# A change to a kernel

A Trainium2 kernel in raw Bass. Each change is traced through the code before it is run; then its result is given, and at the end why.

## The inputs

From the reference program:

~~~python
D_MODEL = 1024
BATCH = 1
SEQ = 2048
DEPTH = 2
DEC_BATCH = 1
DEC_SEQ = 64
PAST_LEN = 2048
CHUNK = 64
HEAD_DIM = 64
QBLK = 128
BRANCH_W = D_MODEL // 2
H_A = BRANCH_W // HEAD_DIM
A_BACK_CHUNKS = 8
A_WINDOW = A_BACK_CHUNKS * CHUNK
A_REL_CLIP = 128
H_B = BRANCH_W // HEAD_DIM
FORGET_BIAS_INIT = 4.0
H_C = BRANCH_W // HEAD_DIM
KV_C = max(1, H_C // 4)
C_WINDOW = 128
C_BACK_CHUNKS = C_WINDOW // CHUNK
H_D = BRANCH_W // HEAD_DIM
H_IDX = 4
D_IDX = 64
TOPK_MAX = 256
NUM_BUCKETS = 32
T5_MAX_DISTANCE = 128
NORM_EPS = 1e-6
NEG_INF = -1e30
N_AB = DEPTH - DEPTH // 2
N_CD = DEPTH // 2
D_A = H_A * HEAD_DIM
D_B = H_B * HEAD_DIM
D_C = H_C * HEAD_DIM
D_D = H_D * HEAD_DIM
D_MIX = D_A + D_B
AB_SIZES = (D_A, D_A, D_A, D_A, D_B, D_B, D_B, D_B, H_B)
CD_SIZES = (D_C, KV_C * HEAD_DIM, KV_C * HEAD_DIM, D_C, D_D, HEAD_DIM, HEAD_DIM, H_IDX * D_IDX, D_IDX, H_IDX, D_D)
P_AB = sum(AB_SIZES)
P_CD = sum(CD_SIZES)
kernel_name = 'hybrid_chunk_stream_encoder_step'
~~~

The reference program's inputs, by name, type and shape:

~~~text
x_prompt: float32 [1, 2048, 1024]
x_sample: float32 [1, 64, 1024]
cache_a_k: float32 [1, 1, 512, 8, 64]
cache_a_v: float32 [1, 1, 512, 8, 64]
cache_b_k: float32 [1, 1, 2048, 8, 64]
cache_b_v: float32 [1, 1, 2048, 8, 64]
cache_b_logf: float32 [1, 1, 2048, 8]
cache_c_k: float32 [1, 1, 128, 2, 64]
cache_c_v: float32 [1, 1, 128, 2, 64]
cache_d_k: float32 [1, 1, 2048, 64]
cache_d_v: float32 [1, 1, 2048, 64]
cache_d_idx: float32 [1, 1, 2048, 64]
norm_g: float32 [2, 1024]
w_in_ab: float32 [1, 1024, 4104]
b_forget: float32 [1, 8]
a_rel_table: float32 [1, 257, 8]
w_out_ab: float32 [1, 1024, 1024]
w_in_cd: float32 [1, 1024, 2756]
sinks_c: float32 [1, 8]
w_out_cd: float32 [1, 1024, 1024]
t5_table: float32 [32, 16]
final_g: float32 [1024]
~~~

## The kernel

This version passes the check below. Parts that the changes do not touch are left out, as marked.

~~~python
import numpy as np
import concourse.bass as bass
from concourse import mybir
from contextlib import ExitStack
F32 = mybir.dt.float32
BF16 = mybir.dt.bfloat16
F32R = mybir.dt.float32r
I32 = mybir.dt.int32
ALU = mybir.AluOpType
ACT = mybir.ActivationFunctionType
AX = mybir.AxisListType
P = 128
D = 1024
KT = D // P
SEQ = 2048
NB = SEQ // P + 1
LAST = NB - 1
ROWS = NB * P
HD = 64
# ... lines 20 to 29 left out
QG2_UNITS = 2 * TUNITS + 2 * NB
# ... lines 31 to 35 left out
SEL_BLOCKS = [*range(FIRST_SEL + 1, NB - N_SIGN + 1), FIRST_SEL, *range(NB - N_SIGN + 1, NB)]
# ... lines 37 to 51 left out
def allocate(nc, stack, prefix):
# ... lines 53 to 59 left out
    def ps(name, shape=(P, BANK), dt=F32):
        return stack.enter_context(nc.psum_tensor(f"{prefix}_{name}", list(shape), dt))
    def sem(name):
        sems.append(nc.alloc_semaphore(f"{prefix}_{name}"))
        return sems[-1]
    return sb, ps, sem
class BiasTiles:
# ... lines 67 to 130 left out
    def keep(self, dve, n):
# ... lines 132 to 137 left out
        elif k == 1:
# ... lines 139 to 142 left out
def first_norm(nc, d, h_hi, h_lo):
    with ExitStack() as st:
        sb, ps, sem = allocate(nc, st, "norm1")
# ... lines 146 to 150 left out
        ss = sb("ss", [P, NB])
        var = sb("var", [P, NB])
        expo = sb("expo", [P, 1])
        rstd = sb("rstd", [P, NB])
        g = sb("g", [P, KT])
        ident = sb("ident", [P, P])
        pT = [ps(f"pT{k}") for k in range(4)]
        consts, squared, varied, rooted, scaled, fixed, turned, kept, rounded, split = (sem(n) for n in (
            "consts", "squared", "varied", "rooted", "scaled", "fixed", "turned", "kept", "rounded", "split"))
# ... lines 160 to 164 left out
        assert pieces_behind(NB - 1).stop == len(tiles.pieces)
        with nc.Block() as block:
            @block.sync
            def _(sp):
                tiles.load(sp)
                sp.dma_start(g[:], d.g1).then_inc(consts, 16)
                sp.dma_start(ident[:], d.ident).then_inc(consts, 16)
                tiles.move(sp)
            @block.scalar
            def _(act):
# ... lines 175 to 187 left out
                for b in range(NB):
                    if b + 1 < NB:
# ... lines 190 to 192 left out
                    if b + NX < NB:
                        load(b + NX)
            @block.gpsimd
            def _(pool):
                nc.gpsimd.memset(expo[:], -0.5).then_inc(fixed, 1)
                pool.wait_ge(fixed, 1)
                for b in range(NB):
# ... lines 200 to 202 left out
                    nc.gpsimd.tensor_tensor(x[b % NX][:], x[b % NX][:], rstd[:, b:b + 1].broadcast_to([P, D]), ALU.mult
                                            ).then_inc(scaled, 1)
            @block.tensor
            def _(pe):
                pe.wait_ge(consts, 32)
                for b in range(NB):
                    pe.wait_ge(scaled, b + 1)
                    for q in range(G):
# ... lines 211 to 213 left out
                        for k in range(CHUNK_TILES):
                            f = (q * CHUNK_TILES + k) * P
                            last = nc.tensor.transpose(pT[u % 4][:, k * P:(k + 1) * P], x[b % NX][:, f:f + P], ident[:])
# ... lines 217 to 220 left out
            def _(dve):
                def variance(b):
                    dve.wait_ge(squared, b + 1)
                    nc.vector.tensor_scalar(var[:, b:b + 1], ss[:, b:b + 1], 1.0 / D, EPS, ALU.mult, ALU.add
# ... lines 225 to 233 left out
                for b in range(NB):
                    if b + 1 < NB:
# ... lines 236 to 238 left out
                    for q in range(G):
# ... lines 240 to 242 left out
                        nc.vector.tensor_tensor(h[b % 2][:, ks, :],
                                                pT[u % 4][:].rearrange("p (k n) -> p k n", k=CHUNK_TILES),
                                                g[:, ks].unsqueeze(2).broadcast_to([P, CHUNK_TILES, P]),
                                                ALU.mult).then_inc(kept, 1)
# ... lines 247 to 250 left out
                leave(NB - 1)
def group_units(kind):
    if kind == "T":
        return [(c, r) for c in range(HALF // P) for r in range(RC)]
    return [(0, b) for b in range(NB)]
def project(nc, sems, hT, W, pA, stage, passes, groups, w_view, dests):
    w_in, w_free, mm, ev, stored, passed_sp = sems
    units = [(j, n, c, r) for j, (kind, _) in enumerate(groups) for n, (c, r) in enumerate(group_units(kind))]
# ... lines 259 to 313 left out
def project_semaphores(sem, banks=2):
# ... lines 315 to 317 left out
def project_ab(nc, d, h_hi, h_lo):
    GW = BANK // 2
    PASSES, GROUPS = 2, 4 * HALF // GW
    with ExitStack() as st:
        sb, ps, sem = allocate(nc, st, "ab")
# ... lines 323 to 344 left out
        units = []
        for j in range(GROUPS):
            mine = [(c, r) for c in range(GW // P) for r in range(RC)] if j < GROUPS // 2 else [(0, b) for b in range(NB)]
# ... lines 348 to 399 left out
        with nc.Block() as block:
# ... lines 401 to 479 left out
            def _(dve):
# ... lines 481 to 489 left out
                nc.vector.scalar_tensor_tensor(az[:], z[:], -1.0, z[:], ALU.mult, ALU.max).then_inc(chain, 1)
# ... lines 491 to 500 left out
HEADS = 8
# ... lines 502 to 504 left out
class KeyPlan:
    def __init__(self, caches):
        self.kinds = [kind for kind in "AB" for _ in range(HEADS)]
        self.n_cache = [caches[kind] for kind in self.kinds]
        self.units = []
        self.maxima, self.max_of = [], []
        self.chunks, self.chunks_of = [], []
        for h, (kind, n_cache) in enumerate(zip(self.kinds, self.n_cache)):
            for first in range(0, NB, GROUP):
                blocks = list(range(first, min(first + GROUP, LAST))) if first < LAST else [LAST]
                u = len(self.units)
                self.units.append((h, blocks))
                begin = len(self.maxima)
# ... lines 518 to 523 left out
                self.max_of.append(range(begin, len(self.maxima)))
                begin = len(self.chunks)
                if first == LAST:
                    pieces = [(t, 0, 1) for t in (range(n_cache, -1, -1) if kind == "A" else range(n_cache + 1))]
                elif kind == "B":
                    pieces = [(t, max(0, t - first), GROUP - max(0, t - first)) for t in range(first + GROUP)]
                elif first == 0:
# ... lines 531 to 541 left out
                self.chunks_of.append(range(begin, len(self.chunks)))
# ... lines 543 to 547 left out
        AHEAD = 5
        due = [mine[0] - AHEAD for mine in self.chunks_of]
        self.early = [u for u in range(len(self.units)) if due[u] <= 0]
        self.max_at = [[] for _ in range(NT)]
        self.rows_at = [[] for _ in range(NT)]
        for u in range(len(self.early), len(self.units)):
            begin = max(due[u - 1], 0)
            steps = due[u] - begin
            mine = list(self.max_of[u])
            for s in range(steps):
                self.max_at[begin + s] += mine[len(mine) * s // steps:len(mine) * (s + 1) // steps]
            self.rows_at[due[u] + 1].append(u)
# ... lines 560 to 563 left out
        for u, mine in enumerate(self.chunks_of):
            self.turn_at[mine[-1] + 2].append(u)
        order = [("bias", 0, x) for x in range(2)]
        for n, u in enumerate(self.early):
            order += list(self.max_of[u])
            if n:
                order.append(("row", u - 1))
        order.append(("row", self.early[-1]))
# ... lines 572 to 592 left out
def attention_by_keys(nc, d, caches, q_src, k_src, v_src, ck_src, cv_src, out_dst):
    plan = KeyPlan(caches)
    NH, kinds, n_cache, WIDEST = 2 * HEADS, plan.kinds, plan.n_cache, max(caches.values())
# ... lines 596 to 598 left out
    AUX = HD + 4
    VW = HD + 1
    with ExitStack() as st:
        sb, ps, sem = allocate(nc, st, "attAB")
        pair = range(2)
        ident = sb("ident", [P, P])
# ... lines 605 to 612 left out
        q_b = [sb(f"q_b{j}", [AUX, ROWS], F32R) for j in pair]
        k_a = [sb(f"k_a{j}", [P, ROWS], F32R) for j in pair]
        k_b = [sb(f"k_b{j}", [AUX, ROWS], F32R) for j in pair]
        c_a = [sb(f"c_a{j}", [P, WIDEST * P], F32R) for j in pair]
        c_b = [sb(f"c_b{j}", [AUX, WIDEST * P], F32R) for j in pair]
        v = [sb(f"v{j}", [P, NB, VW]) for j in pair]
        v_c = [sb(f"v_c{j}", [P, WIDEST, VW]) for j in pair]
        only_q = sb("only_q", [AUX, 1])
        shown = sb("shown", [AUX, 1])
        ident_r = sb("ident_r", [P, P], F32R)
# ... lines 623 to 627 left out
        o_t = [sb(f"o_t{k}", [VW, BANK]) for k in pair]
        rs = [sb(f"rs{k}", [P, GROUP, 1]) for k in pair]
        o = [sb(f"o{k}", [P, NB, PAIR]) for k in pair]
# ... lines 631 to 637 left out
        (consts, fixed, ident_kept, rounded, copied, q_split, k_split, scored, s_free, negated, shifted, t_done, exped, valued, o_kept,
         turned, inverted, o_out, o_stored) = (sem(n) for n in (
            "consts", "fixed", "ident_kept", "rounded", "q_copied", "q_split", "k_split", "scored", "s_free", "negated", "shifted", "t_done",
            "exped", "valued", "o_kept", "turned", "inverted", "o_out", "o_stored"))
# ... lines 642 to 650 stand in the diff
            m = ITEMS * h + n
            if n == 2:
                sp.wait_ge(k_split, 2 * h + 1)
            elif n == 1 and h:
                sp.wait_ge(k_split, 2 * h)
            elif h:
                sp.wait_ge(q_split, h)
            src = (k_src, q_src, ck_src)[n](h)
            for half in (slice(0, HD), slice(HD, P)):
                if n == 2:
                    dst = raw[m % 2][half, 0:n_cache[h] * P]
                else:
                    dst = raw[m % 2][half, :].rearrange("p (r c) -> p r c", c=BANK)
                sp.dma_start(dst, src).then_inc(raw_in[m % 2], 16)
        def forget_loads(sp, h):
# ... lines 666 to 668 left out
            for dst, src in ((k_b[j][FORGET:AUX, 0:SEQ], d.nf[0, :, g, 0:SEQ]),
                             (k_b[j][FORGET:AUX, SEQ:ROWS], d.nf[1, :, g, SEQ:ROWS]),
                             (c_b[j][FORGET:AUX, :], d.nf[1, :, g, 0:SEQ])):
# ... lines 672 to 678 left out
        def value_loads(pool, h):
# ... lines 680 to 685 left out
            pool.dma_start(v_c[j][:, 0:n_cache[h], 0:HD], cv_src(h)).then_inc(v_in[j], 16)
# ... lines 687 to 689 left out
        def round_item(act, h, n):
            j, m = h % 2, ITEMS * h + n
            act.wait_ge(raw_in[m % 2], 32 * (m // 2 + 1))
            if h >= 2:
                act.wait_ge(valued, plan.last_of_head[h - 2] + 1)
            hi, w, scale = ((k_a, ROWS, 1.0), (q_a, ROWS, HD ** -0.5), (c_a, n_cache[h] * P, 1.0))[n]
# ... lines 696 to 701 stand in the diff
            dve.wait_ge(copied, h + 1)
            nc.vector.scalar_tensor_tensor(q_a[j][HD:P, :], raw[m % 2][HD:P, 0:ROWS], HD ** -0.5,
                                           q_a[j][HD:P, :].bitcast(F32), ALU.mult, ALU.subtract).then_inc(q_split, 1)
        def split_keys(pool, h, n):
            j, m = h % 2, ITEMS * h + n
            pool.wait_ge(rounded, m + 1)
            hi, lo, w = ((k_a, k_b, ROWS), None, (c_a, c_b, n_cache[h] * P))[n]
# ... lines 709 to 712 left out
        def bank_free(pe, g):
            if g >= 2:
# ... lines 715 to 717 left out
                elif last[0] == "row":
                    pe.wait_ge(row_kept, last[1] + 1)
                else:
                    pe.wait_ge(bias_kept, 2 * last[1] + last[2] + 1)
        with nc.Block() as block:
# ... lines 723 to 733 stand in the diff
                        if n == 1 and kinds[h] == "B":
                            forget_loads(sp, h)
                    if h % 2 == 1 and h >= 3:
                        store(sp, h // 2 - 1)
# ... lines 738 to 758 left out
            def _(pe):
                def operands(h, b, t):
                    j = h % 2
                    if b < LAST or t == n_cache[h]:
                        k0 = t if b < LAST else LAST
                        return k_a[j], k_b[j], slice(k0 * P, (k0 + 1) * P)
                    return c_a[j], c_b[j], slice(t * P, (t + 1) * P)
                def maximum(m):
                    u, i, _, a, n = plan.maxima[m]
                    h, blocks = plan.units[u]
                    j, b, g = h % 2, blocks[i], plan.use[m]
# ... lines 770 to 775 stand in the diff
                            pe.wait_ge(forget_in[j], 16 * 3 * ((h - HEADS) // 2 + 1))
                    if b == LAST and a == 0:
                        pe.wait_ge(k_split, 2 * h + 2)
                    bank_free(pe, g)
                    tiles = b + 1 if b < LAST else n_cache[h] + 1
                    rows = slice(b * P, (b + 1) * P)
                    if b < LAST:
                        parts = [(0, k_a[j], k_b[j], a, n)]
                    else:
                        old = min(n, n_cache[h] - a)
                        parts = [(0, c_a[j], c_b[j], a, old)] if old > 0 else []
                        if a + n > n_cache[h]:
                            parts.append((n - 1, k_a[j], k_b[j], LAST, 1))
                    diagonal = kinds[h] == "B" and a + n == tiles
                    for x, (at, hi, lo, k0, w) in enumerate(parts):
                        out, ks = p_s[g % 2][:, at * P:(at + w) * P], slice(k0 * P, (k0 + w) * P)
                        nc.tensor.matmul(out, q_a[j][:, rows], hi[:, ks], start=(x == 0), stop=False)
                        done = nc.tensor.matmul(out, q_b[j][:, rows], lo[:, ks], start=False,
# ... lines 794 to 797 left out
                def shift_row(u):
# ... lines 799 to 801 left out
                    for i in range(len(blocks)):
                        done = nc.tensor.matmul(p_s[g % 2][0:FORGET, i * P:(i + 1) * P], shift[u % 2][:, i, :], ident_r[:],
                                                start=(i == 0), stop=(i + 1 == len(blocks)))
                    done.then_inc(row_turned, 1)
                def turn_bias(h):
                    j = h % 2
                    pe.wait_ge(bias_in[j], 16 * (h // 2 + 1))
                    for x, offsets in enumerate((range(0, 4), range(4, 5))):
                        g = plan.use["bias", h, x]
                        bank_free(pe, g)
                        for n, o in enumerate(offsets):
                            done = nc.tensor.transpose(p_s[g % 2][:, n * P:(n + 1) * P],
                                                       bias[j][:, (BAND - o) * P:(BAND - o + 1) * P], ident[:])
                        done.then_inc(bias_turned, 1)
                def scores(c):
# ... lines 817 to 819 left out
                    if c == plan.chunks_of[u][0]:
# ... lines 821 to 823 left out
                    for x, (t, i0, n, at) in enumerate(pieces):
# ... lines 825 to 829 left out
                        done = nc.tensor.matmul(out, lo[:, ks], q_b[j][:, cols], start=False,
# ... lines 831 to 835 left out
                def values(c):
# ... lines 837 to 839 left out
                    if c == plan.chunks_of[u][0] and u >= 2:
# ... lines 841 to 844 left out
                    for x, (t, i0, n, at) in enumerate(pieces):
                        if blocks[0] < LAST:
                            left = v[j][:, t, :]
                        else:
                            left = v_c[j][:, t, :] if t < n_cache[h] else v[j][:, LAST, :]
                        end = c == plan.chunks_of[u][-1] and x + 1 == len(pieces)
                        done = nc.tensor.matmul(p_o[u % 2][0:VW, i0 * P:(i0 + n) * P], left, pt[c % NPT][:, at * P:(at + n) * P],
                                                start=(c == plan.chunks_of[u][0] and x == 0), stop=end)
                    done.then_inc(valued, 1)
                def turn(u):
                    pe.wait_ge(o_kept, u + 1)
                    if u >= 1:
                        pe.wait_ge(o_out, u)
                    for i in range(len(plan.units[u][1])):
# ... lines 859 to 867 stand in the diff
                    if n:
                        shift_row(u - 1)
                shift_row(plan.early[-1])
                scores(0)
                scores(1)
                for c in range(NT):
# ... lines 874 to 879 left out
                    for h in plan.bias_at[c]:
                        turn_bias(h)
# ... lines 882 to 887 left out
            def _(act):
# ... lines 889 to 895 left out
                def keep_row(u):
# ... lines 897 to 900 left out
                    nc.scalar.activation(q_b[h % 2][SHIFT:FORGET, blocks[0] * P:blocks[0] * P + w],
                                         p_s[g % 2][SHIFT:FORGET, 0:w], ACT.Copy).then_inc(row_kept, 1)
                def keep(u):
                    w = len(plan.units[u][1]) * P
                    act.wait_ge(valued, plan.chunks_of[u][-1] + 1)
# ... lines 906 to 911 stand in the diff
                    keep_row(u)
                for c in range(NT):
                    exponent(c)
                    for u in plan.rows_at[c]:
# ... lines 916 to 922 left out
            def _(dve):
# ... lines 924 to 941 left out
                def negate(u):
# ... lines 943 to 947 left out
                                            ).then_inc(negated, 1)
                    dve.wait_ge(negated, 2 * u + 1)
                    if u >= 2:
                        dve.wait_ge(row_turned, u - 1)
# ... lines 952 to 957 stand in the diff
                        g = plan.use["bias", h, x]
                        if h >= 2:
                            dve.wait_ge(bias_laid, h - 1)
                        dve.wait_ge(bias_turned, 2 * h + x + 1)
# ... lines 962 to 973 left out
                def output(u):
# ... lines 975 to 978 left out
                    nc.vector.reciprocal(rs[u % 2][:, 0:n, :], view[:, 0:n, HD:VW]).then_inc(inverted, 1)
                    dve.wait_ge(inverted, u + 1)
                    if u % (2 * NU // NH) == 0 and p >= 2:
                        dve.wait_ge(o_stored, 16 * (p - 1))
# ... lines 983 to 1008 stand in the diff
                    for m in plan.max_of[u]:
                        reduce(m)
                    negate(u)
                add_bias(0)
                add_bias(1)
# ... lines 1014 to 1019 stand in the diff
                            negate(plan.maxima[m][0])
                    for h in plan.bias_at[c]:
                        keep_bias(h)
                    for u in plan.turn_at[c]:
                        output(u)
                    if c in places and places[c][1] == 1:
# ... lines 1026 to 1032 stand in the diff
        self.n_cache = n_cache
        self.block = BLOCK_ORDER if kind == "D" else list(range(NB))
        self.units = [(p, x) for p in range(NB) for x in range(2)]
        self.parts, self.parts_of = [], []
        self.fills, self.fills_of = [], []
        self.chunks, self.chunks_of = [], []
        for u, (p, x) in enumerate(self.units):
# ... lines 1040 to 1043 left out
            cuts = list(range(first, near, CHUNK_TILES)) + [near, end]
# ... lines 1045 to 1047 left out
            begin, fill = len(self.parts), len(self.fills)
# ... lines 1049 to 1056 left out
            self.parts_of.append(range(begin, len(self.parts)))
            self.fills_of.append(range(fill, len(self.fills)))
            begin = len(self.chunks)
            self.chunks += [(u, t) for t in range(first, end)]
            self.chunks_of.append(range(begin, len(self.chunks)))
        self.by_dve = [t >= self.chunks[self.chunks_of[u][-1]][1] - 1 or t % 2 == 1 for u, t in self.chunks]
        self.biased = [sum(self.by_dve[:c + 1]) for c in range(len(self.chunks))]
        self.tiles = [b + 1 if b < LAST else n_cache + 1 for b in self.block]
# ... lines 1065 to 1071 stand in the diff
        self.blocks_at = [[] for _ in range(NT)]
        self.split_at = [[] for _ in range(NT)]
        self.near_at = [[] for _ in range(NT)]
        turns = lambda b: range(-(-self.tiles[b] // CHUNK_TILES)) if kind == "D" else range(0)
        self.early_blocks = sorted({self.units[u][0] for u in self.early})
        late = [f for u in range(len(self.early), len(self.units)) for f in self.fills_of[u]]
        step = NT
        first_fill = {}
        for f in reversed(late):
            u = self.fills[f][0]
            step = min(step, due[u] - 1)
            while step > 0 and len(self.fills_at[step]) == MOST:
                step -= 1
            self.fills_at[step].insert(0, f)
            first_fill[u] = step
        for u in range(len(self.early), len(self.units)):
            self.rows_at[due[u] + 2].append(u)
# ... lines 1089 to 1095 stand in the diff
                if p not in self.early_blocks:
                    ready = max(min(due[max(u - 3, 0)], first_fill[u] - 3), 0)
                    if p >= NQ:
                        ready = max(ready, self.chunks_of[2 * (p - NQ) + 1][-1] - 2)
                    self.blocks_at[ready].append(p)
                    self.split_at[max(min(ready + 2, first_fill[u] - 1), ready)].append(p)
                    self.near_at[due[u]].append(p)
        self.turn_at = [[] for _ in range(NT + 2)]
        for u, mine in enumerate(self.chunks_of):
            self.turn_at[mine[-1] + 2].append(u)
        order = [("mask", b, k) for b in self.early_blocks for k in turns(b)]
        for n, u in enumerate(self.early):
# ... lines 1108 to 1110 left out
        order.append(("row", self.early[-1]))
# ... lines 1112 to 1116 left out
        self.masks_before = [sum(len(turns(x)) for x in range(b)) for b in range(NB + 1)]
        self.last_part = [self.fills[f][1][-1] for f in range(len(self.fills))]
def attention_by_blocks(nc, d, kind, q_first, key_srcs, out_dst):
# ... lines 1120 to 1122 left out
    NK = {"C": 2, "D": 1}[kind]
    SHIFT = HD
    AUX = HD + 2
    VW = HD + 1
    NRAW, NPT, NST, NMASK, NES = 4, 4, 3, 3, 8
    with ExitStack() as st:
        sb, ps, sem = allocate(nc, st, "att" + kind)
        pair, kvs = range(2), range(NK)
        ident = sb("ident", [P, P])
        ident_r = sb("ident_r", [P, P], F32R)
        raw = [sb(f"raw{k}", [P, RC * BANK]) for k in pair]
        k_a = [sb(f"k_a{g}", [P, ROWS], F32R) for g in kvs]
        k_b = [sb(f"k_b{g}", [AUX, ROWS], F32R) for g in kvs]
        c_a = [sb(f"c_a{g}", [P, n_cache * P], F32R) for g in kvs]
        c_b = [sb(f"c_b{g}", [AUX, n_cache * P], F32R) for g in kvs]
        v = [sb(f"v{g}", [P, NB, VW]) for g in kvs]
        v_c = [sb(f"v_c{g}", [P, n_cache, VW]) for g in kvs]
        q_raw = [sb(f"q_raw{k}", [P, HEADS, P]) for k in range(NRAW)]
        q_a = [sb(f"q_a{k}", [P, HEADS, P], F32R) for k in range(NQ)]
        q_b = [sb(f"q_b{k}", [AUX, HEADS, P], F32R) for k in range(NQ)]
        only_q = sb("only_q", [AUX, 1])
# ... lines 1144 to 1150 left out
        shift = [sb(f"shift{k}", [P, GROUP, AUX], F32R) for k in pair]
        o_t = [sb(f"o_t{k}", [VW, BANK]) for k in pair]
# ... lines 1153 to 1169 left out
        (consts, fixed, ident_kept, bias_turned, bias_kept, key_rounded, key_split, v_in, q_rounded, q_copied, q_split,
         mask_turned, mask_kept, near_q, near_k, scored, part_done, negated, shifted, row_turned, row_kept, t_done, t_biased,
         exped, valued, o_kept, turned, inverted, o_out, sink_less, sink_out, sinks_set) = (sem(n) for n in (
            "consts", "fixed", "ident_kept", "bias_turned", "bias_kept", "key_rounded", "key_split", "v_in", "q_rounded",
# ... lines 1174 to 1181 left out
        FIXED = 4 * NK + 2 + 2
        items = [(g, n) for g in kvs for n in range(2)]
        chunks_of_block = lambda b: range(plan.chunks_of[2 * b][0], plan.chunks_of[2 * b + 1][-1] + 1)
        group = lambda x: x if kind == "C" else 0
        off = lambda b: 0 if plan.tiles[b] > 1 else 1
        def key_loads(sp, m):
            g, n = items[m]
            if m >= 2:
                sp.wait_ge(key_split, m - 1)
            own, cached = key_srcs(g)[0:2]
            for half in (slice(0, HD), slice(HD, P)):
                if n == 1:
                    sp.dma_start(raw[m % 2][half, 0:n_cache * P], cached).then_inc(raw_in[m % 2], 16)
                else:
                    sp.dma_start(raw[m % 2][half, :].rearrange("p (r c) -> p r c", c=BANK), own).then_inc(raw_in[m % 2], 16)
        def query_loads(sp, b):
            c = plan.block[b]
            if b >= NRAW:
                sp.wait_ge(q_split, b - NRAW + 1)
            for half in (slice(0, HD), slice(HD, P)):
                for odd in range(2):
                    src = d.qg2[q_first:q_first + TUNITS].rearrange("(c r) p n -> r p c n", r=RC)[
                        c // CHUNK_TILES, odd * HD:(odd + 1) * HD, :, c % CHUNK_TILES * P:(c % CHUNK_TILES + 1) * P]
                    dst = q_raw[b % NRAW][half].rearrange("p (c o) n -> p c o n", o=2)[:, :, odd, :]
                    sp.dma_start(dst, src).then_inc(q_in[b % NRAW], 16)
# ... lines 1207 to 1218 left out
        def value_loads(pool, g):
# ... lines 1220 to 1222 left out
            pool.dma_start(v_c[g][:, :, 0:HD], cached).then_inc(v_in, 16)
        def bank_free(pe, g):
            if g >= 3:
# ... lines 1226 to 1228 left out
                elif last[0] == "row":
                    pe.wait_ge(row_kept, last[1] + 1)
                else:
                    pe.wait_ge(mask_kept, plan.masks_before[last[1]] + last[2] + 1)
        with nc.Block() as block:
# ... lines 1234 to 1250 stand in the diff
                    query_loads(sp, b)
                for b in range(2, NB):
                    if b + NRAW - 3 < NB:
                        query_loads(sp, b + NRAW - 3)
                    if kind == "D" and b + 1 < NB:
# ... lines 1256 to 1258 left out
                for b in range(NB - 3, NB):
# ... lines 1260 to 1263 left out
            def _(pool):
                def prepare(b):
                    s = b % NQ
                    pool.wait_ge(q_rounded, b + 1)
                    nc.gpsimd.tensor_scalar(q_b[s][:], q_a[s][0:AUX].bitcast(F32), only_q[:, 0:1], None, ALU.mult
# ... lines 1269 to 1288 left out
                pool.wait_ge(fixed, FIXED)
# ... lines 1290 to 1305 left out
                if kind == "C":
                    for u in plan.early:
# ... lines 1308 to 1318 left out
            def _(pe):
                def operands(x, p, t):
                    g, b = group(x), plan.block[p]
                    if b < LAST or t == n_cache:
                        k0 = t if b < LAST else LAST
                        return k_a[g], k_b[g], k0
                    return c_a[g], c_b[g], t
                def turn_bias():
                    for n in range(4):
                        bank = (p_t + p_o)[n]
                        for y in range(4):
                            h = n % 2 * 4 + y
                            col = (1 - n // 2) * P
                            done = nc.tensor.transpose(bank[:, y * P:(y + 1) * P], bias[:, h, col:col + P], ident[:])
                        done.then_inc(bias_turned, 1)
# ... lines 1334 to 1343 left out
                def fill(f):
# ... lines 1345 to 1361 left out
                    for y, (i, a, n, at) in enumerate(runs):
# ... lines 1363 to 1366 left out
                        done = nc.tensor.matmul(out, q_b[s][:, h, :], lo[:, ks], start=False, stop=(y + 1 == len(runs)))
                    done.then_inc(scored, 1)
                def shift_row(u):
# ... lines 1370 to 1372 left out
                    for i in range(GROUP):
                        done = nc.tensor.matmul(p_s[g % 3][0:AUX, i * P:(i + 1) * P], shift[u % 2][:, i, :], ident_r[:],
                                                start=(i == 0), stop=(i + 1 == GROUP))
                    done.then_inc(row_turned, 1)
                def scores(c):
# ... lines 1378 to 1380 left out
                    if c == plan.chunks_of[u][0]:
# ... lines 1382 to 1384 left out
                    elif c >= 2:
# ... lines 1386 to 1390 left out
                    done = nc.tensor.matmul(out, lo[:, ks], q_b[s][:, hs, :], start=False, stop=plan.by_dve[c])
# ... lines 1392 to 1396 left out
                def values(c):
                    u, t = plan.chunks[c]
                    b, x = plan.units[u]
                    first, last = plan.chunks_of[u][0], plan.chunks_of[u][-1]
# ... lines 1401 to 1408 left out
                    else:
                        left = v_c[g][:, t, :] if t < n_cache else v[g][:, LAST, :]
                    nc.tensor.matmul(p_o[u % 2][0:VW, :], left, pt[c % NPT][:], start=(c == first), stop=(c == last)
                                     ).then_inc(valued, 1)
                def turn(u):
# ... lines 1414 to 1416 left out
                    for i in range(GROUP):
                        done = nc.tensor.transpose(p_x[:, i * P:i * P + VW], o_t[u % 2][:, i * P:(i + 1) * P], ident[0:VW, 0:VW])
                    done.then_inc(turned, 1)
                pe.wait_ge(consts, N_CONST)
                pe.wait_ge(fixed, FIXED)
                pe.wait_ge(ident_kept, 1)
                turn_bias()
# ... lines 1424 to 1426 left out
                for n, u in enumerate(plan.early):
# ... lines 1428 to 1431 left out
                shift_row(plan.early[-1])
# ... lines 1433 to 1450 left out
            def _(act):
# ... lines 1452 to 1469 left out
                def keep_row(u):
# ... lines 1471 to 1473 left out
                    nc.scalar.activation(q_b[b % NQ][SHIFT:AUX, x * GROUP:(x + 1) * GROUP, :],
                                         p_s[g % 3][SHIFT:AUX, :].rearrange("p (h n) -> p h n", n=P), ACT.Copy).then_inc(row_kept, 1)
# ... lines 1476 to 1487 left out
                    src = s_t[plan.biased[c] % NST] if plan.by_dve[c] else p_t[c % 2]
                    nc.scalar.activation(pt[c % NPT][:], src[:], ACT.Exp).then_inc(exped, 1)
                def keep(u):
                    act.wait_ge(valued, plan.chunks_of[u][-1] + 1)
# ... lines 1492 to 1497 stand in the diff
                    round_queries(b)
                for m in range(1, len(items)):
                    round_keys(m)
# ... lines 1501 to 1503 left out
                for u in plan.early:
# ... lines 1505 to 1521 left out
            def _(dve):
                def split_keys(m):
                    g, n = items[m]
                    hi, lo, w = ((k_a, k_b, ROWS), (c_a, c_b, n_cache * P))[n]
# ... lines 1526 to 1528 left out
                def split_queries(b):
                    s = b % NQ
                    dve.wait_ge(q_copied, b + 1)
                    nc.vector.scalar_tensor_tensor(q_a[s][HD:P], q_raw[b % NRAW][HD:P], HD ** -0.5, q_a[s][HD:P].bitcast(F32),
                                                   ALU.mult, ALU.subtract).then_inc(q_split, 1)
# ... lines 1534 to 1539 left out
                def reduce(f):
# ... lines 1541 to 1544 left out
                    for m in parts:
# ... lines 1546 to 1551 left out
                        elif is_near:
# ... lines 1553 to 1576 left out
                def add_bias(c):
# ... lines 1578 to 1586 left out
                    elif n < 2:
# ... lines 1588 to 1594 left out
                def output(u):
# ... lines 1596 to 1598 left out
                    sums = view[:, :, HD:VW]
# ... lines 1600 to 1608 left out
                    nc.vector.tensor_tensor(o[b % 2][:, x * GROUP * HD:(x + 1) * GROUP * HD].rearrange("p (h c) -> p h c", c=HD),
                                            view[:, :, 0:HD], rs[u % 2][:].broadcast_to([P, GROUP, HD]), ALU.mult).then_inc(o_out, 1)
                for g in kvs:
                    for tile, first in ((k_b, HD), (c_b, HD)):
                        nc.vector.memset(tile[g][first:AUX, :].bitcast(F32), 1.0).then_inc(fixed, 1)
                    nc.vector.memset(v[g][:, :, HD:VW], 1.0).then_inc(fixed, 1)
                    nc.vector.memset(v_c[g][:, :, HD:VW], 1.0).then_inc(fixed, 1)
# ... lines 1616 to 1618 left out
                nc.vector.memset(only_q[HD:AUX, :], 0.0).then_inc(fixed, 1)
                dve.wait_ge(fixed, FIXED)
                dve.wait_ge(consts, N_CONST)
                nc.vector.tensor_copy(ident_r[:], ident[:]).then_inc(ident_kept, 1)
# ... lines 1623 to 1632 left out
                for u in plan.early:
# ... lines 1634 to 1653 left out
def mix_out(nc, d, tag, o_dram, gate_of, w_dram, x_dram, g_dram, hT, rows_dram):
    final = hT is None
    with ExitStack() as st:
        sb, ps, sem = allocate(nc, st, tag)
        W_hi, W_lo = sb("W_hi", [P, KT, D], F32R), sb("W_lo", [P, KT, D], F32R)
        ident = sb("ident", [P, P])
        g = sb("g", [P, D] if final else [P, KT])
        expo = sb("expo", [P, 1])
        pair = range(2)
# ... lines 1663 to 1679 left out
        consts, fixed, passed_sp = sem("consts"), sem("fixed"), sem("passed_sp")
# ... lines 1681 to 1711 left out
        with nc.Block() as block:
            @block.sync
            def _(sp):
                sp.dma_start(ident[:], d.ident).then_inc(consts, 16)
# ... lines 1716 to 1776 left out
            def _(pool):
                nc.gpsimd.memset(expo[:], -0.5).then_inc(fixed, 1)
                pool.wait_ge(fixed, 1)
                def gate(n, s):
                    pool.wait_ge(sig[s], n + 1)
                    pool.wait_ge(rows_in[s], n * 48 + 48)
                    nc.gpsimd.tensor_tensor(gt[s][:], gt[s][:], sg[s][:], ALU.mult).then_inc(gated[s], 1)
                    pool.wait_ge(gated[s], n + 1)
                    nc.gpsimd.tensor_tensor(o[s][:], o[s][:], gt[s][:], ALU.mult).then_inc(mixed[s], 1)
# ... lines 1786 to 1796 left out
            def _(pe):
                pe.wait_ge(consts, 32)
                def lead(n, s):
# ... lines 1800 to 1802 left out
                    for q in range(G):
                        for k in range(CHUNK_TILES):
                            f = (q * CHUNK_TILES + k) * P
                            last = nc.tensor.transpose(pM[q][:, k * P:(k + 1) * P], o[s][:, f:f + P], ident[:])
# ... lines 1807 to 1819 left out
                def turn_normed(n, s):
# ... lines 1821 to 1823 left out
                    for q in range(G):
                        for k in range(CHUNK_TILES):
                            f = (q * CHUNK_TILES + k) * P
                            last = nc.tensor.transpose(pH[q][:, k * P:(k + 1) * P], xn[s][:, f:f + P], ident[:])
# ... lines 1828 to 1836 left out
            def _(dve):
# ... lines 1838 to 1848 left out
                def keep_normed(n, s):
                    for q in range(G):
                        dve.wait_ge(h_turned[s], n * G + q + 1)
                        ks = slice(q * CHUNK_TILES, (q + 1) * CHUNK_TILES)
                        nc.vector.tensor_tensor(hT[:, ks, bass.ds((n * 2 + s) * P, P)],
                                                pH[q][:].rearrange("p (k n) -> p k n", k=CHUNK_TILES),
                                                g[:, ks].unsqueeze(2).broadcast_to([P, CHUNK_TILES, P]),
                                                ALU.mult).then_inc(h_kept[s], 1)
                def trail(n, s):
# ... lines 1858 to 1864 left out
                    nc.vector.tensor_scalar(var[s][:], ss[s][:], 1.0 / D, EPS, ALU.mult, ALU.add).then_inc(varied[s], 1)
                    if final:
                        dve.wait_ge(normed[s], n + 1)
                        nc.vector.tensor_tensor(xn[s][:], xn[s][:], g[:], ALU.mult).then_inc(h_kept[s], 1)
                    elif not is_first(n, s):
# ... lines 1870 to 1875 left out
        sb, ps, sem = allocate(nc, st, "ix")
# ... lines 1877 to 1893 left out
def index_scores(nc, d, sc):
    with ExitStack() as st:
        sb, ps, sem = allocate(nc, st, "is")
        wi = sb("wi", [P, NB, NIDX])
# ... lines 1898 to 1909 left out
        units = []
# ... lines 1911 to 1922 left out
        with nc.Block() as block:
# ... lines 1924 to 1991 left out
            def _(dve):
# ... lines 1993 to 2007 left out
                for u, (n, h, a, w, end) in enumerate(units):
# ... lines 2009 to 2017 left out
                    if h == 0:
                        nc.vector.tensor_scalar(dst, rl[u % 3][:, 0:w * P], weight, None, ALU.mult).then_inc(summed, 1)
                    else:
                        dve.wait_ge(summed, place[(n, h - 1, a)] + 1)
                        nc.vector.scalar_tensor_tensor(dst, rl[u % 3][:, 0:w * P], weight, dst, ALU.mult, ALU.add
# ... lines 2023 to 2027 left out
def top_k(nc, d, sc, sem, sb):
# ... lines 2029 to 2046 left out
    fixed, equal, ranked, roomed, gated, greater, chosen, outed, sent = (sem(n) for n in (
        "fixed", "equal", "ranked", "roomed", "gated", "greater", "chosen", "outed", "sent"))
# ... lines 2049 to 2106 left out
    def masks(dve):
# ... lines 2108 to 2120 left out
        for k in range(N_SIGN):
# ... lines 2122 to 2124 left out
            nc.vector.tensor_scalar(junk[0][:, 0:w], sc[n][:], T[:, n:n + 1], -LOWEST, ALU.is_le, ALU.mult
# ... lines 2126 to 2141 left out
        nc.vector.tensor_scalar(left[:], kept[:], -1.0, TOPK + 0.5, ALU.mult, ALU.add).then_inc(fixed, 1)
# ... lines 2143 to 2149 left out
        for n, w in enumerate(widths):
# ... lines 2151 to 2163 left out
            nc.vector.tensor_tensor(gate[:, 0:w], junk[n % 2][:, 0:w], gate[:, 0:w], ALU.mult).then_inc(chosen, 1)
# ... lines 2165 to 2184 left out
        sb, ps, sem = allocate(nc, st, "cd")
# ... lines 2186 to 2276 left out
def encoder_step(nc, d):
# ... lines 2278 to 2314 left out
    gates2 = [d.qg2[2 * TUNITS + g * NB:2 * TUNITS + (g + 1) * NB].rearrange("b p c -> (b p) c") for g in range(2)]
    mix_out(nc, d, "mix2", d.o2, gates2, d.w_out_cd, d.x1, d.g3.broadcast_to([P, D]), None, d.y)
def kernel(**inputs):
# ... lines 2318 to 2365 left out
    give("ident", _np.eye(P, dtype=_np.float32))
# ... lines 2367 to 2389 left out
    scratch("select", (NB, P, ROWS), BF16)
# ... lines 2391 to 2419 left out
~~~

## The check

Each version is built for the chip and then run in the instruction-level simulator with its race detector on. The run must end, and the outputs must be finite and agree with the reference within bounds. A version can fail by a data race, a semaphore race, a deadlock, NaN or inf, wrong values, a read of memory that it has not written, or a refusal by the build. The simulator fills memory that was never written with NaN and refuses most reads of bytes that still belong to an earlier tile. The race detector takes semaphore waits and drains, with what follows from them, as order. Queue order serves between TensorE's matmuls and transposes, except in the row-tile case below; on another engine it does not order a compute instruction's write after an earlier compute instruction's read, whatever the distance. It also counts as data races, when nothing orders them, two engines on one PSUM bank and 32-partition quadrant, reads included; two matmuls from different row tiles of one tiling mode into one bank and quadrant; and two Pool instructions in which different Q7 cores both read or both write the same 16 partitions, the cores being counted from each operand's start partition. A wait on an engine's compute instruction covers its earlier compute instructions. Most reads of SBUF or PSUM bytes last written under another tensor's name are refused, padding included.

## Change 1, to the kernel above

~~~diff
--- before.py
+++ after.py
@@ -642,9 +642,10 @@
         row_turned, row_kept, bias_turned, bias_kept, bias_laid, t_biased = (sem(n) for n in (
             "row_turned", "row_kept", "bias_turned", "bias_kept", "bias_laid", "t_biased"))
         bias_in = [sem(f"bias_in{k}") for k in pair]
-        ident_in = sem("ident_in")
+        ident_in, second_fixed = sem("ident_in"), sem("second_fixed")
         ITEMS = 3
-        FIXED = 2 * 5 + 2 + 2 + 4
+        FIXED = 5 + 2 + 2 + 2
+        SECOND = 5 + 2
         span = lambda h: plan.last_of_head[h] + 1 - plan.first_of_head[h]
         places = {plan.first_of_head[h] + span(h) * (1 + 2 * n) // 9: (h + 1, n) for h in range(NH - 1) for n in range(ITEMS)}
         def item_loads(sp, h, n):
@@ -696,6 +697,10 @@
             nc.scalar.activation(hi[j][:, 0:w], raw[m % 2][:, 0:w], ACT.Copy, scale=scale).then_inc(rounded, 1)
         def split_queries(dve, h):
             j, m = h % 2, ITEMS * h + 1
+            if h == 0:
+                dve.wait_ge(fixed, FIXED)
+            if h == 1:
+                dve.wait_ge(second_fixed, SECOND)
             dve.wait_ge(rounded, m + 1)
             nc.vector.tensor_scalar(q_b[j][0:FORGET, :], q_a[j][0:FORGET, :].bitcast(F32), only_q[0:FORGET, 0:1], None,
                                     ALU.mult).then_inc(copied, 1)
@@ -723,11 +728,13 @@
             @block.sync
             def _(sp):
                 sp.dma_start(ident[:], d.ident).then_inc(ident_in, 16)
+                item_loads(sp, 0, 0)
                 for h in range(NH):
                     if kinds[h] == "A":
                         bias_loads(sp, h)
                     for n in range(ITEMS):
-                        item_loads(sp, h, n)
+                        if h or n == 2:
+                            item_loads(sp, h, n)
                         if h == 0 and n == 1:
                             for dst, src in ((identb, d.identb), (tri, d.tri), (tri_t, d.tri_t)):
                                 sp.dma_start(dst[:], src).then_inc(consts, 16)
@@ -770,6 +777,8 @@
                     if m == 0 or plan.units[plan.maxima[m - 1][0]][0] != h:
                         pe.wait_ge(k_split, 2 * h + 1)
                         pe.wait_ge(q_split, h + 1)
+                        if h == 1:
+                            pe.wait_ge(second_fixed, SECOND)
                         if h == HEADS:
                             pe.wait_ge(consts, 48)
                         if kinds[h] == "B":
@@ -859,9 +868,9 @@
                         done = nc.tensor.transpose(p_x[:, i * P:i * P + VW], o_t[u % 2][:, i * P:(i + 1) * P], ident[0:VW, 0:VW])
                     done.then_inc(turned, 1)
                 pe.wait_ge(ident_in, 16)
+                turn_bias(0)
                 pe.wait_ge(fixed, FIXED)
                 pe.wait_ge(ident_kept, 2)
-                turn_bias(0)
                 for n, u in enumerate(plan.early):
                     for m in plan.max_of[u]:
                         maximum(m)
@@ -906,6 +915,7 @@
                     if u >= 2:
                         act.wait_ge(turned, u - 1)
                     nc.scalar.activation(o_t[u % 2][:, 0:w], p_o[u % 2][0:VW, 0:w], ACT.Copy).then_inc(o_kept, 1)
+                item_loads(act, 0, 1)
                 for n in range(ITEMS):
                     round_item(act, 0, n)
                 for u in plan.early:
@@ -952,6 +962,17 @@
                     nc.vector.tensor_copy(hi, nm[u % 2][:, 0:n, :]).then_inc(negated, 1)
                     dve.wait_ge(negated, 2 * u + 2)
                     nc.vector.tensor_tensor(lo, nm[u % 2][:, 0:n, :], hi.bitcast(F32), ALU.subtract).then_inc(shifted, 1)
+                def fix_second(x):
+                    if x < 3:
+                        nc.vector.memset((k_b, c_b, q_b)[x][1][HD:AUX, :].bitcast(F32), 1.0).then_inc(second_fixed, 1)
+                    elif x == 3:
+                        nc.vector.memset(v[1][:, :, HD:VW], 1.0).then_inc(second_fixed, 1)
+                        nc.vector.memset(v_c[1][:, :, HD:VW], 1.0).then_inc(second_fixed, 1)
+                    else:
+                        tile = (k_b, c_b)[x - 4]
+                        dve.wait_ge(second_fixed, x - 3)
+                        nc.vector.tensor_scalar(tile[1][HD:AUX, :], tile[1][HD:AUX, :].bitcast(F32), shown[HD:AUX, 0:1], None,
+                                                ALU.mult).then_inc(second_fixed, 1)
                 def keep_bias(h):
                     j = h % 2
                     for x, w in enumerate((BANK, P)):
@@ -983,26 +1004,23 @@
                     nc.vector.tensor_tensor(o[p % 2][:, blocks[0]:blocks[0] + n, h % 2 * HD:(h % 2 + 1) * HD],
                                             view[:, 0:n, 0:HD], rs[u % 2][:, 0:n, :].broadcast_to([P, n, HD]), ALU.mult
                                             ).then_inc(o_out, 1)
-                for j in pair:
-                    nc.vector.memset(k_b[j][HD:AUX, :].bitcast(F32), 1.0).then_inc(fixed, 1)
-                    nc.vector.memset(c_b[j][HD:AUX, :].bitcast(F32), 1.0).then_inc(fixed, 1)
-                    nc.vector.memset(q_b[j][HD:AUX, :].bitcast(F32), 1.0).then_inc(fixed, 1)
-                    nc.vector.memset(v[j][:, :, HD:VW], 1.0).then_inc(fixed, 1)
-                    nc.vector.memset(v_c[j][:, :, HD:VW], 1.0).then_inc(fixed, 1)
+                nc.vector.memset(k_b[0][HD:AUX, :].bitcast(F32), 1.0).then_inc(fixed, 1)
+                nc.vector.memset(q_b[0][HD:AUX, :].bitcast(F32), 1.0).then_inc(fixed, 1)
                 for k in pair:
                     nc.vector.memset(shift[k][:].bitcast(F32), 0.0).then_inc(fixed, 1)
                 nc.vector.memset(only_q[0:HD, :], 1.0).then_inc(fixed, 1)
                 nc.vector.memset(only_q[HD:AUX, :], 0.0).then_inc(fixed, 1)
                 dve.wait_ge(ident_in, 16)
+                nc.vector.tensor_copy(ident_r[:], ident[:]).then_inc(ident_kept, 1)
                 nc.vector.tensor_reduce(shown[HD:AUX, :], ident[HD:AUX, HD:FORGET], AX.X, ALU.max).then_inc(ident_kept, 1)
-                dve.wait_ge(ident_kept, 1)
-                dve.wait_ge(fixed, FIXED - 4)
-                for tile, w in ((k_b, ROWS), (c_b, WIDEST * P)):
-                    for j in pair:
-                        nc.vector.tensor_scalar(tile[j][HD:AUX, :], tile[j][HD:AUX, :].bitcast(F32), shown[HD:AUX, 0:1], None,
-                                                ALU.mult).then_inc(fixed, 1)
-                dve.wait_ge(fixed, FIXED)
-                nc.vector.tensor_copy(ident_r[:], ident[:]).then_inc(ident_kept, 1)
+                nc.vector.memset(c_b[0][HD:AUX, :].bitcast(F32), 1.0).then_inc(fixed, 1)
+                nc.vector.memset(v[0][:, :, HD:VW], 1.0).then_inc(fixed, 1)
+                nc.vector.memset(v_c[0][:, :, HD:VW], 1.0).then_inc(fixed, 1)
+                dve.wait_ge(ident_kept, 2)
+                dve.wait_ge(fixed, FIXED - 2)
+                for tile in (k_b, c_b):
+                    nc.vector.tensor_scalar(tile[0][HD:AUX, :], tile[0][HD:AUX, :].bitcast(F32), shown[HD:AUX, 0:1], None,
+                                            ALU.mult).then_inc(fixed, 1)
                 keep_bias(0)
                 split_queries(dve, 0)
                 for u in plan.early:
@@ -1014,6 +1032,8 @@
                 for c in range(NT):
                     if c + 2 < NT and kind_of(c + 2) == "A":
                         add_bias(c + 2)
+                    if c % 2 == 0 and c // 2 < 6:
+                        fix_second(c // 2)
                     for m in plan.max_at[c]:
                         reduce(m)
                         if m == plan.max_of[plan.maxima[m][0]][-1]:
@@ -1026,7 +1046,7 @@
                         split_queries(dve, places[c][0])
                 for u in plan.turn_at[NT] + plan.turn_at[NT + 1]:
                     output(u)
-BLOCK_ORDER = list(range(NB))
+BLOCK_ORDER = [5, 4, *range(6, NB), 3, 2, 1, 0]
 NQ, MOST = 3, 2
 class BlockPlan:
     def __init__(self, kind, n_cache):
@@ -1065,7 +1085,7 @@
         NT = len(self.chunks)
         AHEAD = 5
         due = [mine[0] - AHEAD for mine in self.chunks_of]
-        self.early = [u for u in range(len(self.units)) if due[u] <= 0]
+        self.early = [u for u in range(len(self.units)) if due[u] <= 0 or u < 2]
         self.fills_at = [[] for _ in range(NT)]
         self.rows_at = [[] for _ in range(NT)]
         self.masks_at = [[] for _ in range(NT)]
@@ -1089,7 +1109,10 @@
             p, x = self.units[u]
             if x == 0:
                 begin = max(due[u - 1], 0)
+                if p >= 2:
+                    begin = max(begin, self.chunks_of[2 * p - 3][-1] - 1)
                 steps = due[u] - begin
+                assert steps > 0
                 turn = [(p, k) for k in turns(p)]
                 for s in range(steps):
                     self.masks_at[begin + s] += turn[len(turn) * s // steps:len(turn) * (s + 1) // steps]
@@ -1234,17 +1257,15 @@
             @block.sync
             def _(sp):
                 sp.dma_start(ident[:], d.ident).then_inc(consts, 16)
+                key_loads(sp, 0)
                 sp.dma_start(bias[:], (d.bias_c if kind == "C" else d.bias_d).rearrange("h p n -> p h n")).then_inc(consts, 16)
                 if kind == "C":
                     sp.dma_start(sink[:], d.sinks.broadcast_to([P, HEADS])).then_inc(consts, 16)
                 else:
                     sp.dma_start(identb[:], d.identb).then_inc(consts, 16)
-                key_loads(sp, 0)
-                query_loads(sp, 0)
                 if kind == "D":
                     for b in range(NMASK):
                         mask_loads(sp, b)
-                query_loads(sp, 1)
                 for m in range(1, len(items)):
                     key_loads(sp, m)
                 for b in range(2, NRAW - 1):
@@ -1492,6 +1513,8 @@
                     if u >= 2:
                         act.wait_ge(turned, u - 1)
                     nc.scalar.activation(o_t[u % 2][:], p_o[u % 2][0:VW, :], ACT.Copy).then_inc(o_kept, 1)
+                query_loads(act, 0)
+                query_loads(act, 1)
                 act.wait_ge(fixed, FIXED)
                 round_keys(0)
                 for b in plan.early_blocks:
~~~

### Trace

1. Hunks in order.
- Semaphores: `second_fixed` is added; `FIXED` becomes 11 and `SECOND` 7.
- `split_queries`: waits on `fixed` for h=0 and on `second_fixed` for h=1.
- SP: `item_loads(sp, 0, 0)` goes first, and item (0,1) leaves SP.
- PE `maximum`: waits on `second_fixed` at head 1.
- PE prologue: `turn_bias(0)` now precedes the waits on `fixed` and `ident_kept`.
- ACT: issues `item_loads(act, 0, 1)`.
- DVE: `fix_second(x)` handles the j=1 tiles; the prologue handles only j=0; the loop calls `fix_second` at even c below 12.
- Block plan: a new `BLOCK_ORDER`, units below 2 always early, a later `begin` for masks, and an assert.
- Block attention: key loads move earlier; query loads 0 and 1 move to ACT.

2. Does `FIXED` match its increments? Before the scaling there are k_b[0], q_b[0], two shift, two only_q, c_b[0], v[0] and v_c[0], which is 9. `dve.wait_ge(fixed, FIXED - 2)` asks for 9. Two `tensor_scalar` writes then give 11, and `ident_kept` reaches 2 from the copy and the reduce. `shown` is read only after `dve.wait_ge(ident_kept, 2)`. The first `split_queries` comes after both scaling operations in DVE order, so its wait for 11 can be met.

3. Does `SECOND` match? x=0,1,2 give one each (3), x=3 gives two (5), x=4 and x=5 one each (7). The total is right. At x=4 the wait is for 1, the k_b memset; at x=5 it is for 2, the c_b memset. The order of the tuple `(k_b, c_b, q_b)` supports both. All increments come from one engine.

4. When do they happen? `if c % 2 == 0 and c // 2 < 6: fix_second(c // 2)` places x=0 at c=0, x=1 at c=2, x=2 at c=4, x=3 at c=6, x=4 at c=8 and x=5 at c=10. The running values after c=0,2,4,6,8,10 are 1,2,3,5,6,7. The count of 7 therefore does not exist before DVE reaches c=10.

5. When does the first waiter need 7? At the bottom of the same DVE loop stands `if c in places and places[c][1] == 1:` followed by `split_queries(dve, places[c][0])`. For head 1, n=1, `places` puts it at `first_of_head[0] + span(0) * 3 // 9`, a third of head 0's chunks. DVE itself must have reached c=10 by then, so span(0) must be at least 30.

6. How long is span(0)? The exact lists for kind A, lines 531 to 541, are left out. The size follows from printed facts. `turn_bias` has offsets 0 to 4, so a block sees up to five key tiles, agreeing with `A_WINDOW` of 512 plus the own tile. The first group has 1+2+3+4=10 tile pairs; each of the next three groups has 20. A score bank holds `BANK` = 512 columns, four pairs, and `scores` walks several pieces per chunk, `for x, (t, i0, n, at) in enumerate(pieces)`, with `at` as position. Full packing gives 3+5+5+5=18 chunks. The last block has five single-width pieces with a four-tile cache, so two chunks. The sum is about 20.

7. How sensitive is that? The widths of a later group are 1,2,3,4,4,3,2,1. Taken in this order without pairing, they pack as 1+2, 3, 4, 4, 3, 2+1: six chunks. Four for the first group, 18 for the others and 2 for the last make 24. Only nearly one piece per chunk (4+8+8+8 and then two or more) reaches 30, and the `at` field speaks against that. The exact packing cannot be read.

8. The trip with span 20: places are 20·1//9=2, 20·3//9=6 and 20·5//9=11. At c=6 DVE runs `fix_second(3)`, bringing the issued count to 5, then reductions, then `split_queries(dve, 1)`. There `dve.wait_ge(second_fixed, SECOND)` asks for 7. The missing two increments are DVE's own instructions at c=8 and c=10, behind this wait in the same stream. No other engine increments `second_fixed`. With span 24 the place is c=8 and the count 6, equally short. DVE stops for ever; PE and ACT then starve on `negated`, bias and output work.

9. Does PE's own wait matter? Head 1's maxima begin at a step near the end of head 0, roughly 13 for span 20, beyond c=10. That wait alone would be satisfiable; the DVE wait is the obstacle.

10. Moved loads. SP's (0,0) fills raw[0]; ACT's (0,1) fills raw[1]; SP's (0,2) reuses raw[0] after `k_split` 1. The `raw_in` semaphores are per slot, and 32 each suffices for `round_item`. `turn_bias(0)` reads only ident and bias, covered by `ident_in` and `bias_in`, and writes the first banks in use order. ACT's queue can issue DMAs as HWDGE. The j=0 vectors are all set before `fixed` reaches 11, which PE awaits.

11. Block plan. With the new `begin`, steps for p≥2 are at most limited to 2L-3, L being the chunks per unit of the preceding position. For D's last position the preceding block is 1, L=2, giving 1. For C, where blocks stay in natural order, L=2 gives 1 as well, so the assert holds. D's first block is 5; its units are forced early by `u < 2`. Query loads 0 and 1 on ACT fill separate slots with separate semaphores, and both precede the rounding. Mask and fill slot ordering lies in omitted lines and is not judged.

12. Weighing. The self-wait on DVE is certain for any head 0 span under 30 chunks, whatever the timing, and occurs before the block attention runs. Nothing earlier in the printed changes fails. The forecast is a hang at `split_queries` for head 1; the remaining doubt is the hidden packing of kind A.

Verdict before the run: it deadlocks (chance of passing: 17 in 100).

### Result

The version deadlocked.

~~~text
DeadlockException: Deadlock detected!
simulate(): machine quiescent with 12 timeline(s) still parked — deadlock:
  Core 0: DVE waits for an instruction of its own.
  The program has branches, so an instruction said to be still to come may never run.
  Core 0: DVE is stuck at I-14708 (EventSemaphore, just before kernel.py:705): attAB_second_fixed (Sem134) is 5 and must be >= 7. DVE I-14732 (TensorScalarPtr, kernel.py:974) would add 1, but comes 17 instructions after this wait, on the same engine; 1 more instruction would add to it.
  Core 0: PE is stuck at I-6343 (EventSemaphore, just before kernel.py:812): attAB_shifted (Sem116) is 3 and must be >= 4. DVE I-14727 (TensorTensor, kernel.py:964) would add 1, but comes 14 instructions after I-14708, where DVE is stuck; 76 more instructions would add to it.
  Core 0: PL is stuck at I-5988 (TensorTens
~~~

## Trying a fix

Step 8 found it: `attAB_second_fixed` is 5, not 7, at DVE's wait in `split_queries(dve, 1)`, and the missing adds, I-14732 among them, follow on DVE itself. PE's `shifted` 3 of 4 starves behind it; the PL line is cut. All six `fix_second` calls must come earlier.

~~~diff
--- before.py
+++ after.py
@@ -1033,6 +1033,6 @@
                     if c + 2 < NT and kind_of(c + 2) == "A":
                         add_bias(c + 2)
-                    if c % 2 == 0 and c // 2 < 6:
-                        fix_second(c // 2)
+                    if c < 6:
+                        fix_second(c)
                     for m in plan.max_at[c]:
                         reduce(m)
~~~

A count of 5 puts the stuck wait at c=6 or c=7. One call per step issues x=5 at c=5, so all seven increments precede it. The waits inside `fix_second` still ask for the first and second memsets, and the order of the calls is unchanged. No memory or semaphore is added. The remaining risk is a fault that the hang hid: the new D block order, its masks and the moved query loads have not run yet. Chance of passing: 70 in 100.

The patched version passed the check.

The run confirms the cause and the cure at this span; no chip ran the patched version. It keeps the second tiles out of the prologue and gives up only the gap of one step between calls. The try's "All six `fix_second` calls must come earlier" is too wide: x=0 stays at c=0, and only x=4 and x=5 were missing at the wait. Hunks such as `BLOCK_ORDER` passed together, none tested alone.

## Why change 1 failed

The deciding rule comes from the code and the message: a wait cannot be met by increments that its own stream issues later. The earlier kernel had no such wait. It set both j tiles in the prologue and waited for them at `dve.wait_ge(fixed, FIXED)`, before the first split. The Trainium skill's page on PSUM calls the VectorE queue strict FIFO, so a chip would hang too (not run).

The trace in hindsight. The forecast was right, by the true cause, and step 8 decided it. That step is inexact only where it has PE starve on `negated`: the message has PE waiting on `shifted`, which `negate` raises last.

Step 7 is false at "Four for the first group" and "make 24": pieces of widths 4, 3, 2 and 1 pack in that order as 4, 3, 2+1, three chunks, so its own packing gives 3+18+2=23. That puts the split at step 7 of the loop with count 5, not at c=8 with count 6 as step 8 of the trace has it for span 24.

Steps 6 and 7 rested on left-out packing lines. The reported 5 settles that doubt: a split at c=6 or c=7 means a span of 18 to 23. Step 11 left omitted mask and fill lines unjudged; the patched version, which keeps those hunks, shows no simulator fault there.

To carry over. When prologue work is spread over a loop and guarded by a semaphore that the same engine also waits on, tabulate the count at each loop step and compare it with the step at which the wait is issued.
